# A change to a kernel

A Trainium2 kernel in Tile for eight cores. Each change is traced through the code before it is run; then its result is given, and at the end why.

## The inputs

From the reference program:

~~~python
D_MODEL = 1024
BATCH = 1
SEQ = 512
DEPTH = 2
N_MIXERS = 2
N_HGRN_LAYERS = (DEPTH + 1) // 2
N_ATTN_LAYERS = DEPTH // 2
HGRN_EXPAND = 128
HGRN_HEADS = D_MODEL // HGRN_EXPAND
HGRN_HEAD_K = HGRN_EXPAND
HGRN_HEAD_V = D_MODEL // HGRN_HEADS
HGRN_CHUNK = 32
ATTN_HEAD_DIM = 64
ATTN_HEADS = D_MODEL // (2 * ATTN_HEAD_DIM)
ATTN_BLOCK = 128
ROPE_THETA = 10000.0
MOE_GROUPS = 4
MOE_EXPERTS_PER_GROUP = 8
MOE_EXPERTS = MOE_GROUPS * MOE_EXPERTS_PER_GROUP
MOE_TOP_K = 2
MOE_FF = D_MODEL // 2
MOE_BLOCK = 256
DEEPNORM_ALPHA = (2 * DEPTH) ** 0.25
DEEPNORM_BETA = (8 * DEPTH) ** -0.25
NORM_EPS = 1e-5
kernel_name = "hybrid_hgrn2_diffattn_hmoe_deepnorm"
_drawn_inputs = setup_float32
def setup_float32(seed: int = 0) -> dict:
    key = jax.random.key(0)
    ks = jax.random.split(key, 24)
    D, F, E = D_MODEL, MOE_FF, MOE_EXPERTS
    nrm = lambda k, shape, s: jax.random.normal(k, shape, jnp.float32) * s
    hgrn_w_in = nrm(ks[6], (N_HGRN_LAYERS, D, 4 * D), D ** -0.5)
    hgrn_w_in = hgrn_w_in.at[:, :, 2 * D:3 * D].multiply(DEEPNORM_BETA)
    attn_w_in = nrm(ks[10], (N_ATTN_LAYERS, D, 3 * D), D ** -0.5)
    attn_w_in = attn_w_in.at[:, :, 2 * D:].multiply(DEEPNORM_BETA)
    return {
        "x": nrm(ks[0], (BATCH, SEQ, D), 1.0),
        "c": nrm(ks[1], (BATCH, D), 1.0),
        "ada_w": nrm(ks[2], (DEPTH, D, 6 * D), 0.5 * D ** -0.5),
        "ada_b": nrm(ks[3], (DEPTH, 6 * D), 0.02),
        "ln_g": 1.0 + nrm(ks[4], (DEPTH, 2, D), 0.02),
        "ln_b": nrm(ks[5], (DEPTH, 2, D), 0.02),
        "hgrn_w_in": hgrn_w_in,
        "hgrn_w_out": nrm(ks[7], (N_HGRN_LAYERS, D, D), DEEPNORM_BETA * D ** -0.5),
        "hgrn_lb": nrm(ks[8], (N_HGRN_LAYERS, HGRN_HEADS * HGRN_HEAD_K), 0.5),
        "hgrn_norm_w": 1.0 + nrm(ks[9], (N_HGRN_LAYERS, HGRN_HEAD_V), 0.02),
        "attn_w_in": attn_w_in,
        "attn_w_out": nrm(ks[11], (N_ATTN_LAYERS, D, D), DEEPNORM_BETA * D ** -0.5),
        "attn_lambda": nrm(ks[12], (N_ATTN_LAYERS, 4, ATTN_HEAD_DIM), 0.1),
        "attn_subln_w": 1.0 + nrm(ks[13], (N_ATTN_LAYERS, 2 * ATTN_HEAD_DIM), 0.02),
        "router_g_w": nrm(ks[14], (DEPTH, D, MOE_GROUPS), D ** -0.5),
        "router_g_b": nrm(ks[15], (DEPTH, MOE_GROUPS), 0.01),
        "router_e_w": nrm(ks[16], (DEPTH, D, E), D ** -0.5),
        "router_e_b": nrm(ks[17], (DEPTH, E), 0.01),
        "moe_w1": nrm(ks[18], (DEPTH, E, D, F), D ** -0.5),
        "moe_w3": nrm(ks[19], (DEPTH, E, D, F), D ** -0.5),
        "moe_w2": nrm(ks[20], (DEPTH, E, F, D), DEEPNORM_BETA * F ** -0.5),
    }
def setup_float32(seed=0):
    import zlib
    import numpy as np
    out = dict(_drawn_inputs(seed))
    spreads = {}
    factors = {'ada_b': 4.767,
     'hgrn_norm_w': 146.846,
     'attn_lambda': 8.0,
     'attn_subln_w': 110.116,
     'router_g_b': 198.155,
     'router_e_b': 168.593}
    for name, (base, spread) in spreads.items():
        noise = np.random.default_rng([zlib.crc32(name.encode()), seed]).standard_normal(out[name].shape)
        drawn = base * np.exp(spread * noise) if base else spread * noise
        out[name] = __import__('jax').numpy.asarray(drawn.astype(out[name].dtype))
    for name, factor in factors.items():
        out[name] = (out[name] * factor).astype(out[name].dtype)
    return out
def setup_inputs():
    return {k: jnp.asarray(v).astype(jnp.bfloat16) for k, v in setup_float32(0).items()}
~~~

## The kernel

This version passes the check below. Parts that the changes do not touch are left out, as marked.

~~~python
import math
import numpy as np
import ml_dtypes
from concourse import mybir
import concourse.bass as bass
from concourse.dve_ops import TENSOR_MUL_SAT
from concourse.kernels.custom_comms.mesh import tile_mesh_allgather_device, tile_mesh_alltoall_device
AF = mybir.ActivationFunctionType
ALU = mybir.AluOpType
AX = mybir.AxisListType
BF = mybir.dt.bfloat16
F32 = mybir.dt.float32
I32 = mybir.dt.int32
F16 = mybir.dt.float16
G = [list(range(8))]
# ... lines 16 to 27 left out
def _consts():
    parts, off = [], {}
    pos = 0
    def add(name, a):
# ... lines 32 to 35 left out
        parts.append(a)
    add("ident", np.eye(128))
# ... lines 38 to 59 left out
def kernel(tc, ins, outs):
    E = mybir.EngineType
    order = tc.manual_schedule(engines={E.PE, E.Activation, E.DVE, E.SP, E.Pool})
    order.__enter__()
    _body(tc, ins, outs, order)
def _body(tc, ins, outs, order):
    nc = tc.nc
    V, S_, T, GP = nc.vector, nc.scalar, nc.tensor, nc.gpsimd
    cnp, coff = _consts()
    NC0 = 256
    cdram = nc.inline_tensor(cnp, name="consts")
# ... lines 71 to 73 left out
    with tc.sbuf_pool(name="sb", bufs=1) as sb, tc.sbuf_pool(name="ex", bufs=4) as ex:
        pid = nc.partition_id()
        consts = sb.tile([128, cnp.shape[1]], BF, name="consts_sb")
        def C(name):
            o, n = coff[name]
            return consts[:, o:o + n]
        ident = C("ident")
        ones = C("ones")
        onesf = sb.tile([128, 128], F32, name="onesf")
        GP.memset(onesf[:], 1.0)
        iota1 = sb.tile([128, 512], F16, name="iota1")
        GP.iota(iota1[:], [[1, 512]], base=1, channel_multiplier=0, allow_small_or_imprecise_dtypes=True)
        mod = sb.tile([128, 96], F32, name="mod")
        modK = sb.tile([128, 2, 2, 8], F32, name="modK")
        vA = sb.tile([128, 66], F32, name="vA")
        vK = sb.tile([128, 2, 4, 8], F32, name="vK")
# ... lines 90 to 92 left out
        for i in range(2):
            GP.memset(wrb[i][:, :, 4:8], 0.0)
            GP.memset(rb[i][:, 4:8], -3.0e38)
        slotid = sb.tile([128, 4], F32, name="slotid")
# ... lines 97 to 99 left out
        PT = sb.tile([128, 4, 512], BF, name="PT", tag="PT")
# ... lines 101 to 110 left out
        def bc(v, n=64):
            return v.unsqueeze(2).to_broadcast([128, 8, n])
        ewt = {}
        eslice = bass.ds
        paced, depth = [], [2]
        junk = sb.tile([1, 64], BF, name="junk")
# ... lines 117 to 123 stand in the diff
                nc.sync.dma_start(out=junk[:, j:j + 1], in_=paced[-depth[0]])
            nc.sync.dma_start(out=out, in_=in_)
            paced.append(probe)
        def gate(ap):
            nc.sync.dma_start(out=(junk if ap.dtype == BF else junk32)[0:1, 0:1], in_=ap)
        def bcast_ag(cc, k, out, in_, pat, **kw):
            return cc.remote_dma_broadcast_einops(out, in_, remote_sem=cc.sems[k], repeat=pat, **kw)
        def load_up(i, g):
# ... lines 132 to 136 left out
            for a in range(0, 4, 2):
                e = bass.ds(h4 + (g * 8 + a), 2)
                pdma(w1[:, a:a + 2, :, :].rearrange("p e k f -> p e (k f)"), ins["moe_w1"][i, e, :, :].rearrange("e (p k) f -> p e (k f)", p=128), w1[0:1, a, 0, 0:1])
                pdma(w3[:, a:a + 2, :, :].rearrange("p e k f -> p e (k f)"), ins["moe_w3"][i, e, :, :].rearrange("e (p k) f -> p e (k f)", p=128), w3[0:1, a, 0, 0:1])
        def load_down(i, g):
            h4 = (pid & 1) * 4
            w2 = ewt[i, g][2]
            for a in range(0, 4, 2):
                e = bass.ds(h4 + (g * 8 + a), 2)
                pdma(w2[:, a:a + 2, :], ins["moe_w2"][i, e, :, :].rearrange("e f d -> f e d"), w2[0:1, a, 0:1])
        HV = []
        def half(r, dt):
            if dt == 0:
                HV.append((sb.tile([128, 8, 64], BF, name="rbf", tag="rbf"), sb.tile([128, 8, 64], BF, name="sqb", tag="sqb")))
# ... lines 151 to 155 left out
        def warm(ps, n, tag="warm"):
            wp = ps.tile([128, 256], F32, name="warm", tag=tag)
            for _ in range(n):
                T.matmul(wp[:], ident, consts[:, 0:256], start=True, stop=True)
        with tc.sbuf_pool(name="hpo", bufs=1) as ho:
# ... lines 161 to 164 left out
            with tc.sbuf_pool(name="ip", bufs=1) as ip:
                c_sb = ip.tile([128, 1], BF, name="c_sb")
                nc.sync.dma_start(out=c_sb[:], in_=ins["c"][0, :].rearrange("(p o) -> p o", o=1))
                nc.scalar.dma_start(out=consts[:, 0:NC0], in_=cdram[:, 0:NC0])
                aw = {}
                def load_aw(i, a):
                    aw[i, a] = ho.tile([128, 2048], BF, name="aw", tag="aw", bufs=3)
                    nc.sync.dma_start(out=aw[i, a][:], in_=ins["ada_w"][i, :, a * 2048:(a + 1) * 2048])
                load_aw(0, 0)
                x_sb = ex.tile([128, 4, 1024], BF, name="x_sb", tag="w2")
                for q in range(4):
                    nc.sync.dma_start(out=x_sb[:, q, :], in_=ins["x"][0, q * 128:(q + 1) * 128, :])
                vecB = ip.tile([96, 128], BF, name="vecB")
                nc.sync.dma_start(out=vecB[:], in_=ins["ada_b"][:, :].rearrange("i (t p) -> (i t) p", p=128))
# ... lines 179 to 186 left out
                V.tensor_tensor(cond[:, 1:2], cf[:], cond[:, 0:1], op=ALU.subtract)
                def modpart(mps, lhs, out):
# ... lines 189 to 193 left out
                    S_.copy(hi[:, :n], p[:, :n, 0])
                    V.tensor_tensor(out, hi[:, :n], p[:, :n, 1], op=ALU.add)
                def std(i, a, j0=0, j1=16):
                    return [aw[i, a][:, j * 128:(j + 1) * 128] for j in range(j0, j1)]
                def alt(i, a, off):
                    v = aw[i, a][:, off:off + 1024].rearrange("r (p k) -> r k p", k=8)
                    return [v[:, k, :] for k in range(8)]
# ... lines 201 to 207 stand in the diff
                    nc.sync.dma_start(out=win[:, :, s, :], in_=ins["hgrn_w_in"][0, :, bass.ds(pid * 128 + s * 1024, 128)].rearrange("(k p) f -> p k f", p=128))
                nc.sync.dma_start(out=consts[:, NC0:], in_=cdram[:, NC0:])
                vecA = ip.tile([66, 128], BF, name="vecA")
                nc.sync.dma_start(out=vecA[64:65, :], in_=ins["hgrn_norm_w"][:, :])
                nc.sync.dma_start(out=vecA[65:66, :], in_=ins["attn_subln_w"][:, :])
                nc.sync.dma_start(out=vecA[0:32, :], in_=ins["ln_g"][:, :, :].rearrange("i j (t p) -> (i j t) p", p=128))
                nc.sync.dma_start(out=vecA[32:64, :], in_=ins["ln_b"][:, :, :].rearrange("i j (t p) -> (i j t) p", p=128))
                load_aw(0, 1)
                load_aw(0, 2)
                nc.sync.dma_start(out=slotid[:], in_=sdram[:, :])
                def load_small(i):
                    nc.sync.dma_start(out=vKb[:, i, 0:2, :], in_=ins["ada_b"][i, 3072:5120].rearrange("(c p k) -> p c k", c=2, p=128))
                    nc.sync.dma_start(out=vKb[:, i, 2, :], in_=ins["ln_g"][i, 0, :].rearrange("(p k) -> p k", p=128))
                    nc.sync.dma_start(out=vKb[:, i, 3, :], in_=ins["ln_b"][i, 0, :].rearrange("(p k) -> p k", p=128))
                    nc.sync.dma_start(out=wrb[i][:, :, 0:4], in_=ins["router_g_w"][i, :, :].rearrange("(k p) f -> p k f", p=128))
                    nc.sync.dma_start(out=wrb[i][:, :, 8:40], in_=ins["router_e_w"][i, :, :].rearrange("(k p) f -> p k f", p=128))
                    nc.sync.dma_start(out=rb[i][:, 0:4], in_=ins["router_g_b"][i:i + 1, :].partition_broadcast(64))
                    nc.sync.dma_start(out=rb[i][:, 8:40], in_=ins["router_e_b"][i:i + 1, :].partition_broadcast(64))
# ... lines 226 to 228 left out
                for q in range(4):
                    for h in range(2):
                        p = ps.tile([128, 4, 128], BF, name="xtp", tag=("xtp", "pj")[h], bufs=(2, 3)[h])
                        for a in range(4):
                            dt = h * 4 + a
                            T.transpose(p[:, a, :], x_sb[:, q, dt * 128:(dt + 1) * 128], ident)
                        if h:
                            V.tensor_copy(xT[:, 4:8, q * 128:(q + 1) * 128], p[:])
                        else:
                            S_.copy(xT[:, 0:4, q * 128:(q + 1) * 128], p[:])
                vB = sb.tile([128, 96], F32, name="vB")
                pv2 = ps.tile([128, 96], BF, name="pv2", tag="pv")
                T.transpose(pv2[:], vecB[:], ident[0:96, 0:96])
                V.tensor_copy(vB[:], pv2[:])
                V.tensor_reduce(mod[:, 0:16], mAall[:].rearrange("p r f -> p f r"), axis=AX.X, op=ALU.add)
                V.tensor_tensor(mod[:, 0:16], mod[:, 0:16], vB[:, 0:16], op=ALU.add)
                V.tensor_scalar(mod[:, 8:16], mod[:, 8:16], 1.0, None, op0=ALU.add)
                for dt in range(8):
                    if dt % 3 == 2:
                        S_.activation(hT[:, dt, :], xT[:, dt, :], AF.Identity, bias=mod[:, dt:dt + 1], scale=mod[:, 8 + dt:9 + dt])
# ... lines 249 to 261 left out
                V.tensor_scalar(xoA[:], xT[:, :, bass.ds(pid * 64, 64)], ALPHA, None, op0=ALU.mult)
                qp = proj(0)
                qb = ho.tile([128, 512], BF, name="qb", tag="qb")
                S_.copy(qb[:], qp[:])
# ... lines 266 to 272 left out
                S_.copy(vb[:], vp[:])
# ... lines 274 to 279 left out
                V.tensor_tensor(ad[:], pd[:], ident.unsqueeze(1).to_broadcast([128, 4, 128]), op=ALU.mult)
                pv = ps.tile([128, 66], BF, name="pv", tag="pv")
                T.transpose(pv[:], vecA[:], ident[0:66, 0:66])
                S_.copy(vA[:], pv[:])
# ... lines 284 to 294 left out
                def finish_mod_v(i):
                    if i == 0:
                        V.tensor_reduce(mBs[:, 0:48], mB0all[:].rearrange("p r f -> p f r"), axis=AX.X, op=ALU.add)
                    else:
                        V.tensor_reduce(mBs[:, 48:112], mB1all[:].rearrange("p r f -> p f r"), axis=AX.X, op=ALU.add)
                def finish_mod_p(i):
                    for dst, so, n in (((16, 0, 16), (32, 24, 16)), ((48, 48, 16), (64, 64, 16), (80, 88, 16)))[i]:
                        GP.tensor_tensor(mod[:, dst:dst + n], mBs[:, so:so + n], vB[:, dst:dst + n], op=ALU.add)
                    for o in ((32,), (56, 80))[i]:
                        GP.tensor_scalar(mod[:, o:o + 8], mod[:, o:o + 8], 1.0, None, op0=ALU.add)
                    GP.tensor_copy(vK[:, i], vKb[:, i])
                    for c, so in (((0, 16), (1, 40)), ((0, 80), (1, 104)))[i]:
                        GP.tensor_tensor(modK[:, i, c, :], mBs[:, so:so + 8], vK[:, i, c, :], op=ALU.add)
                    GP.tensor_scalar(modK[:, i, 1, :], modK[:, i, 1, :], 1.0, None, op0=ALU.add)
            Ks, Wp, cs, bb = [], [], [], []
            def combine(a, b, sc, sh, nm):
                A = sb.tile([128, 8], F32, name=nm + "A")
                B = sb.tile([128, 8], F32, name=nm + "B")
                GP.tensor_tensor(A[:], a, sc, op=ALU.mult)
                GP.tensor_tensor(B[:], b, sc, op=ALU.mult)
                GP.tensor_tensor(B[:], B[:], sh, op=ALU.add)
                return A, B
            def combineA(a, b, nm):
                A = sb.tile([128, 8], F32, name=nm + "A")
                B = sb.tile([128, 8], F32, name=nm + "B")
                GP.tensor_scalar(A[:], a, ALPHA, None, op0=ALU.mult)
                GP.tensor_scalar(B[:], b, ALPHA, None, op0=ALU.mult)
# ... lines 322 to 344 stand in the diff
                b_ = sb.tile([64, 40], F32, name="bb%d" % i)
                V.tensor_copy(c_[:], pr_[:, 0, :])
                V.tensor_tensor(b_[:], pr_[:, 1, :], rb[i][:], op=ALU.add)
                cs.append(c_)
                bb.append(b_)
            if True:
# ... lines 351 to 353 left out
                for k in range(0, 4, 2):
                    pdma(wout[0][k // 4][:, k % 4:k % 4 + 2, :], ins["hgrn_w_out"][0, k * 128:(k + 2) * 128, :].rearrange("(k p) f -> p k f", p=128), wout[0][k // 4][0:1, k % 4, 0:1])
                load_aw(1, 1)
                load_aw(1, 2)
                for k in range(4, 8, 2):
                    pdma(wout[0][k // 4][:, k % 4:k % 4 + 2, :], ins["hgrn_w_out"][0, k * 128:(k + 2) * 128, :].rearrange("(k p) f -> p k f", p=128), wout[0][k // 4][0:1, k % 4, 0:1])
                nc.sync.dma_start(out=lp[:], in_=ins["attn_lambda"][0:1, :, :].rearrange("o a b -> o (a b)").partition_broadcast(128))
                if True:
                    for q in range(4):
                        T.matmul(oT[:, q * 128:(q + 1) * 128], vb[:, q, :], ad[:, q, :], start=(q == 0), stop=False, skip_group_check=True)
                    b0 = tc.collective(replica_groups=G, shared_outs=[mB0all[:]], sems=1)
# ... lines 365 to 370 stand in the diff
                        QV = QQ[:].rearrange("p (q n two h) -> p q n two h", q=4, two=2, h=h)
                        KV = KK[:].rearrange("p (q n two h) -> p q n two h", q=4, two=2, h=h)
# ... lines 373 to 378 stand in the diff
                            T.matmul(OV[:, q, :, 1, :], vb[:, q, :], al[:, q, :], start=False, stop=False, skip_group_check=True)
                        FV = F[:].rearrange("p (n two) -> p n two", two=2)
                        nb = 256 // h
                        Q2 = QQ[:].rearrange("p (n two h) -> p n two h", two=2, h=h)[:, :, 1, :]
                        K2 = KK[:].rearrange("p (n two h) -> p n two h", two=2, h=h)[:, :, 0, :]
                        V.tensor_tensor(Q2, Q2, FV[:, :, 0].unsqueeze(2).to_broadcast([128, nb, h]), op=ALU.mult)
                        GP.tensor_tensor(K2, K2, FV[:, :, 1].unsqueeze(2).to_broadcast([128, nb, h]), op=ALU.mult)
# ... lines 386 to 391 left out
                        if li == 3:
                            hi0 = ho.tile([128, 48], F32, name="hi", tag="hi", bufs=2)
                            S_.copy(hi0[:], mp_[:, :, 0])
                            V.tensor_tensor(mB0[:], hi0[:], mp_[:, :, 1], op=ALU.add)
                        if li == 4:
                            bcast_ag(c0, 0, mB0all[:], mB0[:], "R p f -> S p R f")
# ... lines 398 to 401 left out
                    S_.copy(a1[:], p1[:])
# ... lines 403 to 410 left out
                    S_.copy(a2[:], p2[:])
# ... lines 412 to 421 left out
                    for hh in range(2):
                        hs = slice(hh * 256, hh * 256 + 256)
                        S_.activation(sq[:, hs], oT[:, hs], AF.Square)
                        ss = ps.tile([128, 256], F32, name="ss", tag="xtp", bufs=2)
                        T.matmul(ss[:], ones, sq[:, hs], start=True, stop=True)
                        sss.append(ss)
                    mats = std(1, 0) + std(1, 1) + alt(1, 1, 1024) + std(1, 2) + alt(1, 2, 0)
# ... lines 429 to 435 stand in the diff
                        S_.activation(rs[:, hs], rs[:, hs], AF.Exp, scale=-0.5)
                        V.tensor_tensor(gw[:, hs], gw[:, hs], rs[:, hs], op=ALU.mult)
                        V.tensor_tensor(og[:, hs], oT[:, hs], gw[:, hs], op=ALU.mult)
# ... lines 439 to 444 stand in the diff
                def outproj(i, og, wo, xoA, r, nwarm):
                    oall = sb.tile([128, 8, 64], BF, name="oall", tag="oall")
                    so = [oall[:]] + ([mB1all[:]] if i == 0 else [])
                    with tc.collective(replica_groups=G, shared_outs=so, sems=len(so)) as cc:
                        inc = cc.remote_dma_broadcast_einops(oall[:], og[:].rearrange("p (s f) -> p s f", s=8), remote_sem=cc.sems[0], rearrange="R p S f -> S p R f")
                        if i == 0:
                            bcast_ag(cc, 1, mB1all[:], mB1[:], "R p f -> S p R f")
# ... lines 452 to 469 left out
        def ln_rows(ps, r, halves, W=None):
# ... lines 471 to 477 left out
            for k in range(8):
                T.transpose(tr[k // 4][:, k % 4 * 128:k % 4 * 128 + 128], rbf[:, k, :], ident)
            if W is not None:
                st2 = ps.tile([64, 40], F32, name="st2", tag="st2")
                for k in range(8):
                    T.matmul(st2[:, 0:40], r[:, k, :], W[:, k, :], start=(k == 0), stop=(k == 7))
# ... lines 484 to 486 left out
            mu, m2, va, rs, nm = (sm[:, j:j + 1] for j in range(5))
            V.tensor_scalar(mu, st[:, 36:37], 1.0 / 1024, None, op0=ALU.mult)
            V.tensor_tensor(m2, mu, mu, op=ALU.mult)
            V.scalar_tensor_tensor(va, st[:, 37:38], 1.0 / 1024, m2, op0=ALU.mult, op1=ALU.subtract)
# ... lines 491 to 493 left out
            V.scalar_tensor_tensor(nm, mu, -1.0, rs, op0=ALU.mult, op1=ALU.mult)
            return tr, st2, mu, rs, nm
        def norm_rows(tr, mu, rs, nm):
            zr = sb.tile([64, 1024], BF, name="zr", tag="zr")
            S_.activation(zr[:, 0:512], tr[0][:], AF.Identity, bias=nm, scale=rs)
            V.tensor_scalar(zr[:, 512:1024], tr[1][:], mu, rs, op0=ALU.subtract, op1=ALU.mult)
            return zr
# ... lines 501 to 507 stand in the diff
                    tr, lg, mu, rs, nm = ln_rows(ps, r, HV[-1], Wp[i])
                    zr = norm_rows(tr, mu, rs, nm)
                    zinc = bcast_ag(cc, 0, zall[:], zr[:], "R (q p) f -> S (R p) q f", sizes={"q": 4})
                    L = sb.tile([64, 40], F32, name="L", tag="L")
                    t_ = sb.tile([64, 40], F32, name="t_", tag="t_")
                    V.scalar_tensor_tensor(t_[:], cs[i][:], nm, bb[i][:], op0=ALU.mult, op1=ALU.add)
# ... lines 514 to 521 left out
                    V.tensor_scalar(goh[:], iota1[0:64, 0:4], gif[:], None, op0=ALU.is_equal)
                    V.tensor_scalar(wt[:, 12:16], iota1[0:64, 0:4], gif[:], None, op0=ALU.is_gt)
# ... lines 524 to 528 left out
                    S_.activation(ge[:], L[:, 0:4], AF.Exp, bias=gn[:], accum_out=gsum[:])
                    es = sb.tile([64, 4, 8], F32, name="es", tag="es")
                    V.tensor_tensor(es[:], L[:, 8:40].rearrange("p (g c) -> p g c", g=4), goh[:].unsqueeze(2).to_broadcast([64, 4, 8]), op=ALU.mult)
                    el = sb.tile([64, 8], F32, name="el", tag="el")
                    V.tensor_reduce(el[:], es[:].rearrange("p g c -> p c g"), axis=AX.X, op=ALU.add)
# ... lines 534 to 542 left out
                    V.reduce_sum(den[:], pw[:], axis=AX.X)
# ... lines 544 to 546 left out
                    winc = bcast_ag(cc, 1, wall[:], wt[:], "R (q p) f -> S (R p) q f", sizes={"q": 4})
                    if i == 0:
                        finish_mod_v(1)
                    cc.wait_inc(cc.sems[0], zinc, acquire=[zall[:]])
# ... lines 551 to 557 left out
                else:
# ... lines 559 to 562 left out
                    for s in range(3):
                        pdma(awin[:, :, s, :], ins["attn_w_in"][0, :, bass.ds(pid * 128 + s * 1024, 128)].rearrange("(k p) f -> p k f", p=128), awin[0:1, 0, s, 0:1])
# ... lines 565 to 567 left out
                xs = mp.tile([128, 8, 1024], BF, name="xs")
                S_.activation(xs[:, :, 512:1024], ident[:, 0:1].unsqueeze(2).to_broadcast([128, 8, 512]), AF.Identity, scale=0.0)
                ycomp = mp.tile([128, 1024, 8], BF, name="ycomp")
                gTs = mp.tile([128, 1024], BF, name="gTs")
                S_.activation(gTs[:, 512:1024], ident[:, 0:1].to_broadcast([128, 512]), AF.Identity, scale=0.0)
                rank = mp.tile([128, 4], F32, name="rank")
                P = mp.tile([128, 4, 512], BF, name="P", tag="act", bufs=2)
                ci = mp.tile([1, 8], I32, name="ci")
# ... lines 576 to 578 left out
                wm = mp.tile([128, 4, 32, 4], BF, name="wm", tag="t", bufs=2)
                GP.tensor_copy(wm[:], wall[:, :, bass.ds(h4, 4)].unsqueeze(2).to_broadcast([128, 4, 32, 4]))
                regs, offr = {}, {}
                with tc.psum_pool(name="psR", bufs=1) as ps:
                    cum = ps.tile([128, 6, 4], F32, name="cum")
                    for q in range(4):
                        T.matmul(cum[:, 0:4, :], ones, lt[:, q, :].unsqueeze(1).to_broadcast([128, 4, 4]), start=(q == 0), stop=False, skip_group_check=True)
# ... lines 586 to 592 left out
                    key = mp.tile([128, 4, 4], F32, name="key")
                    V.scalar_tensor_tensor(key[:], cum[:, 0:4, :], 1.0, goh, op0=ALU.add, op1=ALU.mult)
                    V.tensor_reduce(rank[:], key[:], axis=AX.X, op=ALU.add)
                    for q in range(4):
                        V.tensor_scalar(P[:, q, :], iota1[:], rank[:, q:q + 1], None, op0=ALU.is_equal)
# ... lines 598 to 600 left out
                def load_regs(nm, e, g, strided):
# ... lines 602 to 604 left out
                    regs[nm, g] = s1
                    if strided:
                        s8 = e.shape_register(4 + g)
                        e.move_shape([s8], [[(8, rg)]])
                        regs[nm + "8", g] = s8
                def load_off(nm, e, g):
                    offr[nm, g] = e.value_load(ci[0:1, 4 + g:5 + g], min_val=0, max_val=512)
# ... lines 612 to 620 stand in the diff
                    V.tensor_copy(gw_[:], gTs[:, bass.ds(offr["V", g], 512)])
                    gws[g] = gw_[:]
                with tc.psum_pool(name="psD", bufs=1) as ps:
                    lh = zall[:].rearrange("t q (p k) -> t q k p", k=8)
                    KA, KB = Ks[i]
                    def bank(name):
                        return ps.tile([128, 512], F32, name=name, tag="bank", bufs=8)
                    for k in range(8):
                        p = bank("ro")
                        for q in range(4):
                            T.matmul(p[:], lh[:, q, k, :], P[:, q, :], start=(q == 0), stop=(q == 3))
                        if k % 2:
                            V.tensor_scalar(xs[:, k, 0:512], p[:], KA[:, k:k + 1], KB[:, k:k + 1], op0=ALU.mult, op1=ALU.add)
                            load_regs("V", V, k // 2, True)
                            if k > 1:
                                load_off("V", V, k // 2)
                        else:
                            S_.activation(xs[:, k, 0:512], p[:], AF.Identity, bias=KB[:, k:k + 1], scale=KA[:, k:k + 1])
# ... lines 639 to 644 stand in the diff
                    S_.copy(gTs[:, 0:512], gp_[:])
                    window(1)
# ... lines 647 to 653 stand in the diff
                            for q in range(4):
                                T.matmul(xsp[:, k, :], zall[:, q, k * 128:(k + 1) * 128], P[:, q, bass.ds(pid * 64, 64)], start=(q == 0), stop=(q == 3))
                        V.tensor_tensor(xo[:], xsp[:], bc(XA[:]), op=ALU.mult)
                    def up(g, j):
                        w1, w3, _ = ewt[i, g]
                        tr_, vr, ar = regs["T", g], regs["V", g], regs["S", g]
                        if j == 0:
                            acts[g] = mp.tile([128, 4, 512], BF, name="act", tag="act", bufs=2)
                        act, xw, gw_ = acts[g], xws[g], gws[g]
                        h1, h3, gb = bank("h1"), bank("h3"), bank("gb")
                        for h, w in ((h1, w1), (h3, w3)):
                            for k in range(8):
                                T.matmul(h[:].shape_from_register(tr_), w[:, j, k, :], xw[:, k, :].shape_from_register(tr_), start=(k == 0), stop=(k == 7))
                        T.matmul(gb[:].shape_from_register(tr_), ident[:, j:j + 1].to_broadcast([128, 128]), gw_.shape_from_register(tr_), start=True, stop=True)
                        s = mp.tile([128, 512], BF, name="s", tag="s", bufs=2)
                        S_.activation(s[:].shape_from_register(ar), h1[:].shape_from_register(ar), AF.Silu)
# ... lines 670 to 701 stand in the diff
                        mid()
                    for g in range(1, 4):
                        for j in range(4):
                            up(g, j)
                            if g == 3 and j == 3:
                                S_.preload_act_table_set(LNEXP)
                            down(g - 1, (2 * j, 2 * j + 1))
                        if i == 0 and g == 1:
# ... lines 710 to 743 stand in the diff
                        yp = ps.tile([128, 512], F32, name="yp2", tag="yp2", bufs=4)
                        for rr in range(8):
                            T.matmul(yp[:, 0:64], ident, yv[:, rr, dt, :], start=(rr == 0), stop=(rr == 7))
                        V.scalar_tensor_tensor(rout[:, dt, :], yp[:, 0:64], M(i, 5)[:, dt:dt + 1], xo[:, dt, :], op0=ALU.mult, op1=ALU.add)
                        half(rout, dt)
            return rout
        def mid():
            finish_mod_p(1)
            router_prep_p(1)
            H2.append(combine(LNG(0, 1), LNB(0, 1), M(1, 1), M(1, 0), "h2"))
        H2, gb_rows = [], []
        tkf = sb.tile([128, 4], F32, name="tkf")
        tid = sb.tile([128, 4], mybir.dt.uint32, name="tid")
        r = moe(0, r, mid, 20)
        with tc.sbuf_pool(name="ap", bufs=1) as ap:
            wout1 = ap.tile([128, 8, 1024], BF, name="wout1")
            zall2 = ap.tile([128, 4, 1024], BF, name="zall2")
            with tc.collective(replica_groups=G, shared_outs=[zall2[:]], sems=1) as cc, tc.psum_pool(name="psM", bufs=1) as ps:
                tr, _, mu, rs, nm = ln_rows(ps, r, HV[-1])
                router_prep_t(ps, 1)
                zr = norm_rows(tr, mu, rs, nm)
                router_prep_v(1)
                zinc = bcast_ag(cc, 0, zall2[:], zr[:], "R (q p) f -> S (R p) q f", sizes={"q": 4})
# ... lines 767 to 769 left out
            for k in range(0, 8, 2):
                pdma(wout1[:, k:k + 2, :], ins["attn_w_out"][0, k * 128:(k + 2) * 128, :].rearrange("(k p) f -> p k f", p=128), wout1[0:1, k, 0:1])
# ... lines 772 to 777 left out
            V.tensor_reduce(lsum[:], lpm[:], axis=AX.X, op=ALU.add)
# ... lines 779 to 781 left out
            V.tensor_tensor(nlam[:], lexp[:, 1:2], lexp[:, 0:1], op=ALU.subtract)
# ... lines 783 to 788 left out
            with tc.psum_pool(name="psF", bufs=4) as ps:
# ... lines 790 to 795 left out
                for k in range(8):
                    p = sp("ht", BF, [128, 4, 128])
                    for q in range(4):
                        T.transpose(p[:, q, :], zall2[:, q, k * 128:(k + 1) * 128], ident)
# ... lines 800 to 802 left out
                    else:
                        S_.activation(hv, p[:], AF.Identity, bias=HB[:, k:k + 1], scale=HA[:, k:k + 1])
                qkv = ap.tile([128, 4, 384], BF, name="qkv")
                for q in range(4):
# ... lines 807 to 811 left out
                    else:
                        S_.copy(qkv[:, q, :], p[:, 0:384])
                Pm2 = ap.tile([128, 4, 64], BF, name="Pm2")
                V.tensor_copy(Pm2[:], PT[:, :, bass.ds(pid * 64, 64)])
                tbs, rots = [], []
                def unperm(sl):
                    p = ob4("qk")
                    for q in range(4):
                        T.matmul(p[:], qkv[:, q, sl * 128:(sl + 1) * 128], PT[:, q, :], start=(q == 0), stop=(q == 3))
                    tb = ap.tile([128, 512], BF, name="tb", tag="tb", bufs=2)
                    S_.copy(tb[:], p[:])
                    tbs.append(tb)
                def rotm(m):
                    p2 = sp("arot")
                    T.matmul(p2[:], C("rot"), tbs[m][:], start=True, stop=True)
                    rots.append(p2)
                def rope(m):
                    ro = ap.tile([128, 512], BF, name="ro%d" % m)
                    rb_ = ap.tile([128, 512], BF, name="rb_", tag="rb_", bufs=2)
                    V.tensor_tensor(ro[:], tbs[m][:], C("cos"), op=ALU.mult)
                    V.tensor_tensor(rb_[:], rots[m][:], C("sin"), op=ALU.mult)
                    if m == 0:
                        V.tensor_tensor(ro[:], ro[:], rb_[:], op=ALU.add)
                        return ro
                    for a in range(2):
                        hp = slice(64 * a, 64 * a + 64)
                        V.tensor_tensor(krm[a][hp, :], ro[hp, :], rb_[hp, :], op=ALU.add)
# ... lines 839 to 843 left out
                for m in range(2):
                    GP.memset(krm[m][64 - 64 * m:128 - 64 * m, :], 0.0)
                xs = ps.tile([128, 8, 64], F32, name="xs2", tag="o", bufs=4)
                def own2(ks):
                    for k in ks:
                        for q in range(4):
                            T.matmul(xs[:, k, :], zall2[:, q, k * 128:(k + 1) * 128], Pm2[:, q, :], start=(q == 0), stop=(q == 3))
# ... lines 851 to 855 left out
                for t in range(4):
                    for q in range(4):
                        T.matmul(vp[:, t * 128:(t + 1) * 128], PT[:, q, t * 128:(t + 1) * 128], qkv[:, q, 256:384], start=(q == 0), stop=(q == 3))
                vb = ap.tile([128, 4, 128], BF, name="avb", tag="vb")
                S_.copy(vb[:], vp[:].rearrange("p (q f) -> p q f", q=4))
# ... lines 861 to 867 left out
                def smax(q, m, p, o):
                    n = (q + 1) * 128
                    T.matmul(p[:, o:o + n], qr[:, q * 128:q * 128 + 128], krm[m][:, :n], start=True, stop=False, skip_group_check=True)
                    T.matmul(p[:, o + n - 128:o + n], ident, C("neg"), start=False, stop=True, skip_group_check=True)
                def rmax(q, m, p, o):
                    mx = ap.tile([128, 1], BF, name="mx", tag="mx", bufs=8)
                    V.reduce_max(mx[:], p[:, o:o + (q + 1) * 128], axis=AX.X)
                    mxs[q, m] = mx
                pTs = {}
                def sT(j, m, p, o):
                    n = (4 - j) * 128
                    T.matmul(p[:, o:o + n], krm[m][:, j * 128:j * 128 + 128], qr[:, j * 128:512], start=True, stop=False, skip_group_check=True)
                    T.matmul(p[:, o:o + 128], C("neg"), ident, start=False, stop=False, skip_group_check=True)
                    for q in range(3, j - 1, -1):
                        c = o + (q - j) * 128
                        T.matmul(p[:, c:c + 128], mxs[q, m][:, 0:1].to_broadcast([128, 128]), C("nident"), start=False, stop=True, skip_group_check=True)
# ... lines 884 to 888 left out
                def fill(n):
                    for _ in range(n):
                        T.matmul(wps[:, 0:256], ident, consts[:, 0:256], start=True, stop=True)
                oS = {}
                def pv(j):
# ... lines 894 to 914 left out
                V.tensor_tensor(xo2[:], xs[:], bc(X2[0][:]), op=ALU.mult)
# ... lines 916 to 923 left out
                for j in (1, 0):
# ... lines 925 to 929 left out
                    if j == 1:
# ... lines 931 to 933 left out
                        pv(3)
                        pv(2)
                pv(1)
                pv(0)
# ... lines 938 to 962 left out
        with tc.sbuf_pool(name="fp", bufs=1) as fp, tc.psum_pool(name="psG", bufs=1) as ps:
            fall = fp.tile([128, 4, 1024], BF, name="fall")
            cm = tc.collective(replica_groups=G, shared_outs=[fall[:, 0:2, :], fall[:, 2:4, :]], sems=2)
            cc = cm.__enter__()
            tr, _, mu, rs, nm = ln_rows(ps, r, HV[-1])
# ... lines 968 to 971 left out
            S_.activation(za[:], tr[0][:], AF.Identity, bias=nm, scale=rs)
            V.scalar_tensor_tensor(zf[:, 512:1024], tr[1][:], mu, gB[:, 512:1024], op0=ALU.subtract, op1=ALU.mult)
# ... lines 974 to 976 left out
            finc = [bcast_ag(cc, h, fall[:, 2 * h:2 * h + 2, :], zr[32 * h:32 * h + 32, :], "R (q p) f -> S (R p) q f", sizes={"q": 2}) for h in range(2)]
# ... lines 978 to 982 left out
            for q in range(4):
                d = GP.indirect_dma_start(out=outs[0][0, :, :], out_offset=bass.IndirectOffsetOnAxis(ap=tid[:, q:q + 1], axis=0), in_=fall[:, q, :], in_offset=None)
                for e in st:
                    tc.declare_no_dep(d.ins, e, reason="every slot holds another token, so the rows differ")
                st.append(d.ins)
~~~

## The check

Each version is built for the chip and then run in the instruction-level simulator with its race detector on. The run must end, and the outputs must be finite and agree with the reference within bounds. A version can fail by a data race, a semaphore race, a deadlock, NaN or inf, wrong values, a read of memory that it has not written, or a refusal by the build. The simulator fills memory that was never written with NaN and refuses most reads of bytes that still belong to an earlier tile. Tile gives a tile its slot at its first write; tiles of one tag take their slots in the order in which the code first writes them, while other ready work may be reordered; a deadlock over slots is found when the kernel is built.

## Change 1, to the kernel above

~~~diff
--- before.py
+++ after.py
@@ -117,7 +117,6 @@
         junk32 = sb.tile([1, 1], F32, name="junk32")
         epsT = sb.tile([128, 1], F32, name="epsT")
         V.memset(epsT[:], EPS)
-        stage = sb.tile([128, 512, 8], BF, name="stage")
         def pdma(out, in_, probe):
             if len(paced) >= depth[0]:
                 j = len(paced) % 64
@@ -201,7 +200,6 @@
                 warm(ps, 8, "modp")
                 modpart(ps, std(0, 0), mA[:])
                 tile_mesh_allgather_device(tc, mAall[:], mA[:], "R p f -> S p R f", replica_groups=G)
-                GP.memset(stage[:], 0.0)
                 for s in (1, 0, 2, 3):
                     if s == 1:
                         gate(mA[0:1, 0:1])
@@ -322,23 +320,24 @@
                 return A, B
             wfs, prs, Bs = {}, {}, {}
             def router_prep_p(i):
-                KA, KB = combine(vK[:, i, 2, :], vK[:, i, 3, :], modK[:, i, 1, :], modK[:, i, 0, :], "k%d" % i)
                 A, B = combine(LNG(i, 0), LNB(i, 0), M(i, 4), M(i, 3), "s%d" % i)
-                Ks.append((KA, KB))
                 wf = sb.tile([128, 8, 40], F32, name="wf", tag="wf")
                 GP.tensor_copy(wf[:], wrb[i][:])
                 W = sb.tile([128, 8, 40], F32, name="Wp%d" % i)
                 GP.tensor_tensor(W[:], wf[:], A[:].unsqueeze(2).to_broadcast([128, 8, 40]), op=ALU.mult)
                 Wp.append(W)
-                wfs[i], Bs[i] = wf, B
+                GP.tensor_tensor(wf[:], wf[:], B[:].unsqueeze(2).to_broadcast([128, 8, 40]), op=ALU.mult)
+                Ks.append(combine(vK[:, i, 2, :], vK[:, i, 3, :], modK[:, i, 1, :], modK[:, i, 0, :], "k%d" % i))
+                wfs[i] = wf
+            def router_prep_s(i):
+                WS = sb.tile([128, 2, 40], F32, name="WS", tag="WS")
+                V.tensor_reduce(WS[:, 0, :], Wp[i][:].rearrange("p k f -> p f k"), axis=AX.X, op=ALU.add)
+                V.tensor_reduce(WS[:, 1, :], wfs[i][:].rearrange("p k f -> p f k"), axis=AX.X, op=ALU.add)
+                Bs[i] = WS
             def router_prep_t(ps, i):
-                wf, B, W = wfs[i], Bs[i], Wp[i]
                 pr_ = ps.tile([64, 2, 40], F32, name="pr_", tag="pv")
                 prs[i] = pr_
-                for k in range(8):
-                    T.matmul(pr_[:, 1, :], B[:, k:k + 1].to_broadcast([128, 64]), wf[:, k, :], start=(k == 0), stop=(k == 7))
-                for k in range(8):
-                    T.matmul(pr_[:, 0, :], onesf[:, 0:64], W[:, k, :], start=(k == 0), stop=(k == 7))
+                T.matmul(pr_[:], onesf[:, 0:64], Bs[i][:], start=True, stop=True)
             def router_prep_v(i):
                 pr_ = prs[i]
                 c_ = sb.tile([64, 40], F32, name="cs%d" % i)
@@ -365,6 +364,7 @@
                     c0 = b0.__enter__()
                     mats = std(0, 1) + alt(0, 1, 1024) + std(0, 2) + alt(0, 2, 0)
                     mp_ = ps.tile([128, 48, 2], F32, name="modp", tag="modp", bufs=1)
+                    wfill = ps.tile([128, 256], F32, name="wfill", tag="pv")
                     for li, h in enumerate(LEVELS):
                         n = 64 // h
                         pl = ps.tile([128, 4, 64], F32, name="pl", tag="pj", bufs=3)
@@ -373,6 +373,8 @@
                         OV = oT[:].rearrange("p (q n two h) -> p q n two h", q=4, two=2, h=h)
                         for q in range(4):
                             T.matmul(pl[:, q, :], KK[:, q * 128:(q + 1) * 128], QV[:, q, :, 1, :], start=True, stop=True)
+                        for _ in range(3):
+                            T.matmul(wfill[:], ident, consts[:, 0:256], start=True, stop=True)
                         al = ho.tile([128, 4, 64], BF, name="al", tag="al", bufs=3)
                         V.tensor_tensor(al[:], pl[:], C("m%d" % h).unsqueeze(1).to_broadcast([128, 4, 64]), op=ALU.mult)
                         for q in range(4):
@@ -429,7 +431,8 @@
                     mp_ = ps.tile([128, 64, 2], F32, name="modp", tag="modp", bufs=1)
                     for j in range(64):
                         T.matmul(mp_[:, j, :], mats[j], cond[:], start=True, stop=True)
-                    router_prep_t(ps, 0)
+                    for _ in range(11):
+                        T.matmul(wfill[:], ident, consts[:, 0:256], start=True, stop=True)
                     for hh in range(2):
                         hs = slice(hh * 256, hh * 256 + 256)
                         S_.activation(rs[:, hs], sss[hh][:], AF.Ln, bias=epsT[:], scale=1.0 / 128)
@@ -439,6 +442,8 @@
                     hi1 = ho.tile([128, 64], F32, name="hi1")
                     S_.copy(hi1[:], mp_[:, :, 0])
                     V.tensor_tensor(mB1[:], hi1[:], mp_[:, :, 1], op=ALU.add)
+                    router_prep_s(0)
+                    router_prep_t(ps, 0)
                     router_prep_v(0)
                 psA.__exit__(None, None, None)
                 r = sb.tile([128, 8, 64], F32, name="r", tag="r")
@@ -501,7 +506,7 @@
         def moe(i, r, mid, nwarm):
             rout = sb.tile([128, 8, 64], F32, name="rout", tag="r2")
             with tc.sbuf_pool(name="mp", bufs=1) as mp:
-                zall = mp.tile([128, 4, 1024], BF, name="zall", tag="xw", bufs=2)
+                zall = mp.tile([128, 4, 1024], BF, name="zall", tag="xw", bufs=3)
                 wt = sb.tile([64, 16], BF, name="wt", tag="wt")
                 wall = mp.tile([128, 4, 16], BF, name="wall")
                 with tc.collective(replica_groups=G, shared_outs=[zall[:], wall[:]], sems=2) as cc, tc.psum_pool(name="psL", bufs=1) as ps:
@@ -612,9 +617,8 @@
                 xws, gws = {0: xs[:, :, 0:512]}, {0: gTs[:, 0:512]}
                 acts = {}
                 def window(g):
-                    xw = mp.tile([128, 8, 512], BF, name="xw", tag="xw", bufs=2)
-                    e, nm = (GP, "G") if g == 2 else (V, "V")
-                    e.tensor_copy(xw[:], xs[:, :, bass.ds(offr[nm, g], 512)])
+                    xw = mp.tile([128, 8, 512], BF, name="xw", tag="xw", bufs=3)
+                    V.tensor_copy(xw[:], xs[:, :, bass.ds(offr["V", g], 512)])
                     xws[g] = xw[:]
                 def window_g(g):
                     gw_ = mp.tile([128, 512], BF, name="gw_", tag="gw_", bufs=1)
@@ -639,6 +643,7 @@
                             load_regs("S", S_, k // 2, True)
                             if k:
                                 load_regs("T", T, k // 2 - 1, False)
+                                load_off("S", S_, k // 2)
                     gp_ = bank("gp_")
                     for q in range(4):
                         T.matmul(gp_[:], wm[:, q].rearrange("p a b -> p (a b)"), P[:, q, :], start=(q == 0), stop=(q == 3))
@@ -647,7 +652,6 @@
                     load_regs("T", T, 3, False)
                     xo = sb.tile([128, 8, 64], F32, name="xo", tag="xoA", bufs=2)
                     XA, XB = X1[i]
-                    load_off("G", GP, 2)
                     def own():
                         xsp = ps.tile([128, 8, 64], F32, name="xsp", tag="bank", bufs=8)
                         for k in range(8):
@@ -670,32 +674,54 @@
                         t = mp.tile([128, 512], BF, name="t", tag="t", bufs=2)
                         V.custom_op(TENSOR_MUL_SAT, out=t[:].shape_from_register(vr), in0=h3[:].shape_from_register(vr), in1=s[:].shape_from_register(vr), s0=BIG, s1=-BIG)
                         V.custom_op(TENSOR_MUL_SAT, out=act[:, j, :].shape_from_register(vr), in0=gb[:].shape_from_register(vr), in1=t[:].shape_from_register(vr), s0=BIG, s1=-BIG)
-                        if g == 2 and j == 1:
+                        if g == 1 and j == 1:
                             window(3)
+                        if g == 1:
+                            back(j)
+                        if i == 0 and g == 3 and j == 0:
+                            router_prep_s(1)
                         if g < 3 and j == 3:
                             window_g(g + 1)
                     def down(g, dts):
                         w2 = ewt[i, g][2]
                         tr_, vr, ar = regs["T", g], regs["V", g], regs["S", g]
                         v8, a8 = regs["V8", g], regs["S8", g]
-                        stg = stage[:] if g < 3 else xs[:].rearrange("p k s -> p (k s)")[:, 0:4096].rearrange("p (s k) -> p s k", k=8)
                         for dt in dts:
                             p = bank("ro")
                             for j in range(4):
                                 T.matmul(p[:].shape_from_register(tr_), w2[:, j, dt * 128:(dt + 1) * 128], acts[g][:, j, :].shape_from_register(tr_), start=(j == 0), stop=(j == 3))
-                            if dt % 2:
-                                V.tensor_copy(stg[:, :, dt].shape_from_register(v8), p[:].shape_from_register(vr))
+                            e, nm = (V, "V") if dt % 2 else (S_, "S")
+                            if g == 0:
+                                o_, i_ = ycomp[:, 0:512, dt].shape_from_register(v8 if dt % 2 else a8), p[:].shape_from_register(vr if dt % 2 else ar)
                             else:
-                                S_.activation(stg[:, :, dt].shape_from_register(a8), p[:].shape_from_register(ar), AF.Identity)
-                        if dts[-1] < 7:
+                                o_, i_ = ycomp[:, bass.ds(offr[nm, g], 512), dt], p[:]
+                            d = e.tensor_copy(o_, i_) if dt % 2 else e.activation(o_, i_, AF.Identity)
+                            for x in evs[1 - dt % 2]:
+                                tc.declare_no_dep(d.ins, x, reason="the two engines write other columns")
+                            evs[dt % 2].append(d.ins)
+                    evs = [[], []]
+                    rh = mp.tile([128, 2, 4], BF, name="rh")
+                    rr_ = sb.tile([128, 512], F32, name="rr_", tag="r")
+                    V.tensor_copy(rh[:, 0, :], rank[:])
+                    V.tensor_tensor(rh[:, 1, :], rank[:], rh[:, 0, :], op=ALU.subtract)
+                    def ranks():
+                        rp_ = bank("rp_")
+                        rv = rp_[:].rearrange("m (r q j) -> m r q j", r=8, q=4)
+                        for q in range(4):
+                            for a in range(2):
+                                T.matmul(rv[:, :, q, :], rh[:, a, q:q + 1].to_broadcast([128, 128]), ident, start=(a == 0), stop=(a == 1))
+                        S_.copy(rr_[:], rp_[:])
+                    def back(q):
+                        if i == 0:
+                            V.tensor_scalar(PT[:, q, :], rr_[:], slotid[:, q:q + 1], None, op0=ALU.is_equal)
                             return
-                        if g == 0:
-                            GP.tensor_copy(ycomp[:, 0:512, :], stg)
-                        elif g != 2:
-                            V.tensor_copy(ycomp[:, bass.ds(offr["V", g], 512), :], stg)
+                        V.scalar_tensor_tensor(PT[:, q, :], rr_[:], slotid[:, q:q + 1], iota1[:], op0=ALU.is_equal, op1=ALU.mult, accum_out=tkf[:, q:q + 1])
+                        if q == 3:
+                            V.tensor_scalar(tid[:], tkf[:], -1.0, None, op0=ALU.add)
                     for j in range(4):
                         up(0, j)
                     own()
+                    ranks()
                     window(2)
                     GP.tensor_tensor(xo[:], xo[:], bc(XB[:]), op=ALU.add)
                     if mid is not None:
@@ -710,34 +736,15 @@
                             load_up(1, 0)
                             load_down(1, 0)
                             depth[0] = 2
-                    V.tensor_copy(ycomp[:, bass.ds(offr["V", 2], 512), :], stage[:])
                     down(3, range(8))
                     if i == 1:
                         for a, (nm, tg, nb) in enumerate((("gB", "xoA", 2), ("bB", "r", 1))):
                             t = sb.tile([64, 1024], BF, name=nm, tag=tg, bufs=nb)
                             nc.sync.dma_start(out=t[:], in_=ins[("ln_g", "ln_b")[a]][1, 1:2, :].partition_broadcast(64))
                             gb_rows.append(t)
-                yrecv = mp.tile([128, 8, 512], BF, name="yrecv", tag="xw", bufs=2)
+                yrecv = mp.tile([128, 8, 512], BF, name="yrecv", tag="xw", bufs=3)
                 tile_mesh_alltoall_device(tc, yrecv[:], ycomp[:].rearrange("p s k -> p (s k)")[:, 0:4096].rearrange("p (s f) -> p s f", s=8), replica_groups=G)
                 with tc.psum_pool(name="psE", bufs=1) as ps:
-                    rh = mp.tile([128, 2, 4], BF, name="rh")
-                    V.tensor_copy(rh[:, 0, :], rank[:])
-                    V.tensor_tensor(rh[:, 1, :], rank[:], rh[:, 0, :], op=ALU.subtract)
-                    rp_ = ps.tile([128, 512], F32, name="rp_")
-                    rv = rp_[:].rearrange("m (r q j) -> m r q j", r=8, q=4)
-                    for q in range(4):
-                        for a in range(2):
-                            T.matmul(rv[:, :, q, :], rh[:, a, q:q + 1].to_broadcast([128, 128]), ident, start=(a == 0), stop=(a == 1))
-                    rr_ = mp.tile([128, 512], F32, name="rr_", tag="act", bufs=2)
-                    S_.copy(rr_[:], rp_[:])
-                    for q in range(4):
-                        if i == 0:
-                            V.tensor_scalar(PT[:, q, :], rr_[:], slotid[:, q:q + 1], None, op0=ALU.is_equal)
-                        else:
-                            eq = mp.tile([128, 512], F32, name="eq", tag="act", bufs=2)
-                            V.scalar_tensor_tensor(eq[:], rr_[:], slotid[:, q:q + 1], iota1[:], op0=ALU.is_equal, op1=ALU.mult, accum_out=tkf[:, q:q + 1])
-                    if i == 1:
-                        V.tensor_scalar(tid[:], tkf[:], -1.0, None, op0=ALU.add)
                     warm(ps, 16 if i == 0 else 14)
                     yv = yrecv[:].rearrange("p r (f k) -> p r k f", k=8)
                     for dt in range(8):
~~~

### Trace

1. Hunks in order.
 - `stage` (8 KiB per partition) and its memset go.
 - `router_prep_p` multiplies `wf` by `B` in place. New `router_prep_s` reduces into `WS`, and `router_prep_t` becomes one matmul into `pr_` (tag "pv").
 - `wfill` (tag "pv") takes filler matmuls: 3 per level, then 11.
 - `router_prep_t(ps, 0)` moves after `mB1`, behind the new `router_prep_s(0)`.
 - Tag "xw" goes from 2 to 3 buffers, and `window` always runs on V.
 - `load_off("S", ...)` is added and `load_off("G", ...)` removed.
 - In `up`, `window(3)` moves from g = 2 to g = 1, and `up` gains `back(j)` at g = 1 and `router_prep_s(1)`.
 - `down` evacuates PSUM straight into `ycomp`, with `declare_no_dep`.
 - `rh`, `rr_` (now `sb` tag "r"), `ranks` and `back` move out of psE. `eq` is dropped, with `PT` taking its place.

2. Router algebra. Before, row 1 was the sum over k and p of B[p,k]·wf[p,k,f], and row 0 the sum of W. Now `WS[:, 0, :]` is the sum over k of `Wp[i]`, and `WS[:, 1, :]` the sum over k of wf·B. The matmul with `onesf[:, 0:64]` sums over p: shapes [128,64] and [128,2,40] give [64,2,40], 320 bytes in one bank. Does the in-place product spoil W? `W` is computed from `wf` by the preceding GP instruction, and each core touches only its own partitions. Values agree. One matmul with start=True sets both rows.

3. Who writes `wfs[1]` and `Wp[1]` before `router_prep_s(1)`? `mid()` calls `router_prep_p(1)` before the loop over g = 1..3, and the reduction is issued at g = 3, j = 0. `router_prep_t(ps, 1)` follows after `moe(0, ...)`. `WS` has one slot; the first one was read by the i = 0 matmul long before. Closed. The call of `router_prep_p(0)` is in left-out lines; the old `router_prep_t(ps, 0)` already needed its results earlier than the new position.

4. Tag "pv". `pv` is copied out by `S_.copy(vA[:], pv[:])` before `wfill` is first written. The last of the 11 fills precedes `router_prep_t(ps, 0)` in code, so `pr_` takes the slot after them. 256 fp32 is 1 KiB, within a bank. No cycle.

5. Tag "xw", three slots: `zall` 0, window 1 slot 1, window 2 slot 2, window 3 slot 0, `yrecv` slot 1. Window 3 is written during `up(1, 1)`; the last printed read of `zall` is in `own()`, which precedes g = 1. `yrecv` needs window 1, last read by `up(1, 3)`. No deadlock. Space: one more 8 KiB slot replaces the 8 KiB `stage`.

6. Offsets. V loads at k = 3, 5, 7, giving g = 1, 2, 3. S loads at k = 2, 4, 6, giving 1, 2, 3. `window(1)` comes after them. No use of the key "G" is left in the changed lines. Each engine uses its own register.

7. `rr_` in tag "r", 512 fp32 = 2 KiB, as `r` is. The incoming `r` was consumed by `ln_rows`, so the slot frees. At i = 1, `bB` takes the slot after `down(3, ...)`, when `back(3)` at `up(1, 3)` is past. `ranks()` runs before g = 1, so `rr_` is written before `back(0)`. Does bf16 `PT` as output damage ids above 256? `accum_out` is fp32 `tkf`, and the Trainium skill's VectorE page states that compute is FP32 internal; the elementwise output is not read as the id. `PT`'s attention readers precede moe(1). Closed as far as the lines show.

8. `ycomp` writes, race. V writes odd `dt` and S even `dt`: element (s, dt) lies at byte 16s + 2dt, so the columns are disjoint. Successive groups overlap in s, but the same dt always returns to the same engine, and only cross-engine pairs are declared independent. Ascending groups overwrite the tail of the one before. Closed.

9. `down`, extents. For every g the matmuls write `p[:].shape_from_register(tr_)`, only that group's count of columns. For g = 0 the evacuation reads `p[:].shape_from_register(vr ...)`, equal extent. For g = 1, 2, 3 it is `i_ = p[:]`, all 512 fp32 columns. With a count near 128, columns 128 to 511 of this `p` were not written under its name. Who wrote them?

10. `bank("ro")` is a fresh tile of tag "bank", 8 buffers. The opening gathers named "ro" write 512 columns in all eight slots, followed by `gp_`, `xsp`, `rp_` and register-shaped `h1`, `h3`, `gb`. So the leftover bytes are finite but belong to earlier tiles; a group would have to hold all 512 tokens for the read to be covered. The four groups share 512 slots, so at most one could.

11. Could the leftovers be harmless in value? For g = 1 at offset c0 the tail lands at c0 + c1 onward, where g = 2 and g = 3 write again. The tail of g = 3 begins at 512, and the all-to-all sends only columns 0 to 511. The result would therefore be right in numbers. The check, however, refuses most reads of bytes still owned by an earlier tile, whatever becomes of the value. The removed code avoided this: register-shaped copies into `stage`, zeroed once, and the whole-window read was of `stage` itself, or for g = 3 of `xs`, which was wholly written.

12. Correction on certainty: if ownership followed the static pattern of `p[:]` instead of the elements written, the read would count as covered. The printed lines do not settle that; ownership by bytes makes it a refusal.

13. Weighing. Router, slots, registers, tags and column races close. The remaining fault is the 512-column read of a partly written PSUM tile, first met at `down(1, ...)` in the first MoE layer, before any output exists. It is met on every schedule. The forecast is a refused read of another tile's bytes; the doubt is only how the register-shaped write is booked.

Verdict before the run: it reads memory that it has not written, or goes out of bounds (chance of passing: 42 in 100).

### Result

The version read memory that it had not written, or went out of bounds.

~~~text
concourse.bass_interp.WorkerFailure: Worker process crashed during simulation: 1 (exit code 1), 2 (exit code 1), 3 (exit code 1), 4 (exit code 1), 5 (exit code 1), 6 (exit code 1), 7 (exit code 1), 8 (exit code 1)
Worker 1 raised RuntimeError: Attempt to read data for psum tensor ro_1801 (id: 96) accessed memory that's potentially conflicting with
- rp__1561 (line 631, id: 72)
(The other workers' errors are in this exception's `raised`, and on stderr.)
~~~

## Trying a fix

Steps 9 and 11 found it: `ro_1801` is the `p` of `down`, whose `i_ = p[:]` reads 512 columns after register-shaped matmuls, and the bytes behind them still belong to `rp__1561`. Filling the bank first keeps direct evacuation; shaping the read too would need a register shape on an offset slice.

~~~diff
--- before.py
+++ after.py
@@ -689,4 +689,6 @@
                         for dt in dts:
                             p = bank("ro")
+                            if g:
+                                T.matmul(p[:], ident, xs[:, 0, 512:1024], start=True, stop=True)
                             for j in range(4):
                                 T.matmul(p[:].shape_from_register(tr_), w2[:, j, dt * 128:(dt + 1) * 128], acts[g][:, j, :].shape_from_register(tr_), start=(j == 0), stop=(j == 3))
~~~

The added matmul writes zeros to all 512 columns, so every byte belongs to the new `ro` before `p[:]` is read. The next matmul has `start=True` and replaces the valid columns. Zero tails are overwritten by later groups or fall past slot 511. The second half of `xs` is no longer reused. Remaining risks are faults hidden behind this one: the interleaved `ycomp` writes on two engines, and `accum_out` beside the bf16 `PT` output. Chance of passing: 70 in 100.

The patched version passed the check.

The pass confirms that covering all 512 columns before the read removes the refusal. On a chip, where the patched version was not run, the sent values were likely the same before, so the patch likely only quiets the check. The price is eight more full-width matmuls for each of g = 1, 2, 3 in each MoE layer. The two risks in the forecast did not show. Giving the copy a register shape on both sides was not tried.

## Why change 1 failed

The check refuses most reads of bytes that still belong to an earlier tile; its text says so. Writing part of a tile does not cover the rest. Before the change, `down` read PSUM by register-shaped copies, and its whole-window reads were of `stage`, zeroed once, or of `xs`, wholly written.

On a chip (not run) the Trainium skill's PSUM page says unwritten bytes keep old data and stay readable, so likely only the checker objects.

The trace in hindsight. The forecast was right. Steps 9 and 10 decided it, and step 10 listed the earlier tile among the candidates. Step 13 weighed it rightly.

The result settles step 12's doubt: a register-shaped write counts only what it wrote. Step 11's "begins at 512", and the fix's sentence on where the zero tails go, rest on offsets in left-out lines. The trace named no second fault, and the patched version showed none.

To carry over. When a copy out of PSUM changes from a register-shaped extent to a full-tile read, check that this same tile, not an earlier one in its slot, was written over every column read.
